# A change to a kernel

A Trainium2 kernel in Tile for eight cores. Each change is traced through the code before it is run; then its result is given, and at the end why.

## The inputs

From the reference program:

~~~python
D_MODEL = 1024
BATCH = 1
SEQ = 512
DEPTH = 1
ATTN_HEADS = 8
HEAD_DIM = 64
ATTN_WIDTH = ATTN_HEADS * HEAD_DIM
LRU_WIDTH = D_MODEL - ATTN_WIDTH
LRU_BLOCKS = 8
LRU_BLOCK_DIM = LRU_WIDTH // LRU_BLOCKS
MIX_WIDTH = ATTN_WIDTH + LRU_WIDTH
IN_WIDTH = 4 * ATTN_WIDTH + 2 * LRU_WIDTH
MOBA_BLOCK = 256
MOBA_TOPK = 3
QUERY_CHUNK = 8
CONV_WIDTH = 4
LRU_C = 8.0
ROPE_THETA = 10000.0
EPS = 1e-6
kernel_name = "hymba_moba_rglru_block"
_drawn_inputs = setup_float32
def setup_float32(seed: int = 0) -> dict:
    key = jax.random.key(0)
    ks = jax.random.split(key, 20)
    f32 = jnp.float32
    nrm = lambda k, shape, s: jax.random.normal(k, shape, f32) * s
    u = jax.random.uniform(ks[13], (DEPTH, LRU_WIDTH), f32, 0.9, 0.999)
    a0 = u ** (1.0 / LRU_C)
    lru_lambda = jnp.log(a0) - jnp.log1p(-a0)
    return {
        "x": nrm(ks[0], (BATCH, SEQ, D_MODEL), 1.0),
        "c": nrm(ks[1], (BATCH, D_MODEL), 1.0),
        "w_mod": nrm(ks[2], (DEPTH, D_MODEL, 3 * D_MODEL), 0.5 * D_MODEL ** -0.5),
        "b_mod": nrm(ks[3], (DEPTH, 3 * D_MODEL), 0.01),
        "norm_gain": 1.0 + nrm(ks[4], (DEPTH, D_MODEL), 0.02),
        "w_in": nrm(ks[5], (DEPTH, D_MODEL, IN_WIDTH), D_MODEL ** -0.5),
        "conv_w": nrm(ks[6], (DEPTH, CONV_WIDTH, LRU_WIDTH), CONV_WIDTH ** -0.5),
        "conv_b": nrm(ks[7], (DEPTH, LRU_WIDTH), 0.01),
        "w_rgate": nrm(ks[8], (DEPTH, LRU_BLOCKS, LRU_BLOCK_DIM, LRU_BLOCK_DIM), LRU_BLOCK_DIM ** -0.5),
        "b_rgate": nrm(ks[9], (DEPTH, LRU_BLOCKS, LRU_BLOCK_DIM), 0.01),
        "w_igate": nrm(ks[10], (DEPTH, LRU_BLOCKS, LRU_BLOCK_DIM, LRU_BLOCK_DIM), LRU_BLOCK_DIM ** -0.5),
        "b_igate": nrm(ks[11], (DEPTH, LRU_BLOCKS, LRU_BLOCK_DIM), 0.01),
        "lru_lambda": lru_lambda,
        "attn_out_gain": 1.0 + nrm(ks[14], (DEPTH, ATTN_WIDTH), 0.02),
        "lru_out_gain": 1.0 + nrm(ks[15], (DEPTH, LRU_WIDTH), 0.02),
        "w_out": nrm(ks[16], (DEPTH, MIX_WIDTH, D_MODEL), MIX_WIDTH ** -0.5),
        "final_gain": 1.0 + nrm(ks[17], (D_MODEL,), 0.02),
    }
def setup_float32(seed=0):
    import zlib
    import numpy as np
    out = dict(_drawn_inputs(seed))
    spreads = {}
    factors = {'b_mod': 6.109,
     'norm_gain': 8.0,
     'conv_b': 8.0,
     'w_rgate': 2.699,
     'b_rgate': 64.0,
     'b_igate': 64.0,
     'attn_out_gain': 34.192,
     'lru_out_gain': 32.214,
     'final_gain': 8.583}
    for name, (base, spread) in spreads.items():
        noise = np.random.default_rng([zlib.crc32(name.encode()), seed]).standard_normal(out[name].shape)
        drawn = base * np.exp(spread * noise) if base else spread * noise
        out[name] = __import__('jax').numpy.asarray(drawn.astype(out[name].dtype))
    for name, factor in factors.items():
        out[name] = (out[name] * factor).astype(out[name].dtype)
    return out
def setup_inputs():
    return {k: jnp.asarray(v).astype(jnp.bfloat16) for k, v in setup_float32(0).items()}
~~~

## The kernel

This version passes the check below.

~~~python
import math
import numpy as np
from concourse import mybir, bass
from concourse.libnrt import PhysicalAddress, logical_to_physical_core_id
from concourse.replica_groups import get_dma_mask_from_physical
F = mybir.dt.float32
B = mybir.dt.bfloat16
H = mybir.dt.float16
A = mybir.AluOpType
AF = mybir.ActivationFunctionType
AX = mybir.AxisListType
ET = mybir.EngineType
ALL = ("core_a", "core_b", "hbm")
GROUPS = [list(range(8))]
def input_shard_spec():
    return {
        "conv_w": (None, None, ALL),
        "conv_b": (None, ALL),
        "w_rgate": (None, ALL, None, None),
        "b_rgate": (None, ALL, None),
        "w_igate": (None, ALL, None, None),
        "b_igate": (None, ALL, None),
        "lru_lambda": (None, ALL),
        "attn_out_gain": (None, ALL),
        "lru_out_gain": (None, ALL),
    }
def rope_table():
    pos = np.arange(512, dtype=np.float32)
    inv = 10000.0 ** (-np.arange(0, 64, 2, dtype=np.float32) / 64)
    ang = (pos[:, None] * inv[None, :].astype(np.float32)).T
    c, s = np.cos(ang), np.sin(ang)
    t = np.stack([np.concatenate([c, c, c, c]), np.concatenate([s, -s, s, -s])], 1)
    return np.ascontiguousarray(t.reshape(128, 1024)).astype(np.float16)
def kernel(tc, ins, outs):
    nc = tc.nc
    v, s, g, t, sp = nc.vector, nc.scalar, nc.gpsimd, nc.tensor, nc.sync
    out = outs[0]
    with (
        tc.sbuf_pool(name="sb", bufs=1) as pool,
        tc.tile_pool(name="ps", bufs=8, space=bass.MemoryType.PSUM) as pp,
        tc.manual_schedule(engines={ET.PE, ET.Activation, ET.DVE, ET.Pool, ET.SP}),
    ):
        def T(name, shape, dt):
            return pool.tile(shape, dt, name=name)
        def P(name, shape, dt=F):
            return pp.tile(shape, dt, name=name, tag="b")
        x = [T(f"x{j}", [128, 1024], B) for j in range(4)]
        sm = T("sm", [32, 128], B)
        prm = T("prm", [8, 64], B)
        prm2 = T("prm2", [2, 64], B)
        bg = T("bg", [8, 128], B)
        wm = T("wm", [128, 8, 256], B)
        wg1 = T("wxv", [128, 8, 2, 64], B)
        wg2 = T("wqk", [128, 8, 2, 64], B)
        wg3 = T("wzz", [128, 8, 2, 64], B)
        rope = T("rope", [128, 2, 512], H)
        rt = nc.inline_tensor(rope_table())
        wmg = T("wmg", [128, 8, 128], B)
        wgb = T("wgb", [128, 2, 128], B)
        xres = T("xres", [128, 2, 256], B)
        fgb = T("fgb", [128, 256], B)
        wo = T("wo", [128, 8, 1024], B)
        mod = T("mod", [128, 2], F)
        def wload(w, i, grp):
            sp.dma_start(
                out=w[:, :, i, :],
                in_=ins["w_in"][0, :, bass.ds(pid * 64 + grp * 512, 64)].rearrange("(k p) c -> p k c", p=128),
            )
        pid = sp.partition_id()
        def xload(e, j):
            e.dma_start(out=x[j][:], in_=ins["x"][0, j * 128:(j + 1) * 128, :])
        xload(s, 0)
        s.dma_start(out=sm[0:8, :], in_=ins["c"][0].rearrange("(k p) -> k p", p=128))
        xload(s, 1)
        xload(sp, 2)
        s.preload_act_table_set("natural_log_exp_and_others")
        sp.dma_start(out=wm[:], in_=ins["w_mod"][0, :, bass.ds(pid * 256, 256)].rearrange("(k p) c -> p k c", p=128))
        xload(sp, 3)
        wload(wg1, 0, 4)
        wload(wg1, 1, 2)
        sp.dma_start(out=prm[0:4, :], in_=ins["conv_w"][0])
        sp.dma_start(out=prm[4:5, :], in_=ins["conv_b"][:, :])
        sp.dma_start(out=prm[5:6, :], in_=ins["b_rgate"][0])
        sp.dma_start(out=prm[6:7, :], in_=ins["b_igate"][0])
        sp.dma_start(out=prm[7:8, :], in_=ins["lru_lambda"][:, :])
        big = [T(f"big{q}", [128, 8, 256], B) for q in range(2)]
        ones = T("ones", [128, 512], B)
        ident = T("ident", [128, 128], B)
        identh = T("identh", [128, 128], H)
        perm = T("perm", [128, 128], H)
        maskq = T("maskq", [128, 128], B)
        maskk = T("maskk", [128, 128], B)
        zer = T("zer", [128, 128], B)
        istk = T("istk", [128, 64], H)
        half2 = T("half2", [128, 2], B)
        onesf = T("onesf", [32, 64], F)
        mixs = [T(f"mixs{q}", [128, 8, 18], F) for q in range(2)]
        pair = T("pair", [128, 128], F)
        eps = T("eps", [128, 1], F)
        one1 = T("one1", [128, 1], F)
        lnh = T("lnh", [128, 1], F)
        tiny = T("tiny", [128, 1], F)
        mhalf = T("mhalf", [128, 1], F)
        v1 = T("v1", [128, 4, 128], B)
        xl = T("xl", [64, 515], B)
        NEG = -1.0e30
        v.memset(ones[:], 1.0)
        v.memset(zer[:], 0.0)
        g.affine_select(ident[:], ones[:, 0:128], [[-1, 128]], A.is_equal, 0.0, base=0, channel_multiplier=1)
        g.dma_start(out=sm[8:16, :], in_=ins["norm_gain"][0].rearrange("(k p) -> k p", p=128))
        g.dma_start(out=sm[16:32, :], in_=ins["b_mod"][0, 0:2048].rearrange("(k p) -> k p", p=128))
        v.memset(mhalf[:], -0.5)
        v.memset(eps[:], 1e-6)
        v.memset(one1[:], 1.0)
        v.memset(tiny[:], 1e-24)
        v.memset(lnh[:], math.log(0.5))
        v.memset(wgb[:], 0.0)
        v.memset(xl[:, 0:3], 0.0)
        v.memset(v1[:, :, 64:128], 1.0)
        qT = T("qT", [128, 512], H)
        kT = T("kT", [128, 512], H)
        v.memset(qT[64:128, :], 0.0)
        v.memset(kT[64:128, :], 0.0)
        v.memset(half2[:], 0.0)
        v.memset(half2[0:64, 0:1], 1.0)
        v.memset(half2[64:128, 1:2], 1.0)
        v.memset(onesf[:], 1.0)
        v.tensor_copy(identh[:], ident[:])
        pv = perm[:].rearrange("p (a b c) -> p a b c", a=2, b=2)
        iv = ident[:].rearrange("p (a b c) -> p a b c", a=2, b=2)
        for b in range(2):
            v.tensor_copy(pv[:, :, b, :], iv[:, :, 1 - b, :])
        v.tensor_tensor(istk[:], ident[:, 0:64], ident[:, 64:128], A.add)
        v.tensor_tensor(pair[:].rearrange("p (a b) -> p a b", a=4), istk[:, None, 0:32].to_broadcast([128, 4, 32]),
                        istk[:, None, 32:64].to_broadcast([128, 4, 32]), A.add)
        g.affine_select(maskq[:], zer[:], [[-1, 128]], A.is_ge, NEG, base=0, channel_multiplier=1)
        g.affine_select(maskk[:], zer[:], [[1, 128]], A.is_ge, NEG, base=0, channel_multiplier=-1)
        def warm(n, w=128):
            p = P("warm", [128, w])
            for _ in range(n):
                t.matmul(p[:], ones[:, 0:128], ones[:, 0:w], start=True, stop=True)
        xT = T("xT", [128, 8, 512], H)
        hT = T("hT", [128, 8, 512], H)
        ssA = T("ssA", [128, 4], F)
        ssB = T("ssB", [128, 4], F)
        ssx = T("ssx", [128, 4], F)
        rstd = T("rstd", [128, 4], F)
        junkA = T("junkA", [128, 512], B)
        junkB = T("junkB", [128, 512], B)
        tps, dgs = {}, {}
        cf = T("cf", [128, 8], F)
        ce = T("ce", [128, 8], F)
        cd1 = T("cd1", [128, 8], F)
        cr = T("cr", [128, 8], F)
        cact = T("cact", [128, 8], H)
        smt = T("smt", [128, 32], F)
        pm = T("pm", [128, 8], F)
        def sq(j):
            c = slice(j, j + 1)
            s.activation(junkA[:], x[j][:, 0:512], AF.Square, accum_out=ssA[:, c])
            v.scalar_tensor_tensor(junkB[:], x[j][:, 512:1024], 1.0, x[j][:, 512:1024], A.mult, A.mult, accum_out=ssB[:, c])
        def ss(j):
            c = slice(j, j + 1)
            v.tensor_scalar(ssx[:, c], ssA[:, c], ssB[:, c], 1024e-6, A.add, A.add)
            g.tensor_tensor(rstd[:, c], ssx[:, c], mhalf[:], A.pow)
        def dg(j):
            dgs[j] = T(f"dg{j}", [128, 128], H)
            v.tensor_scalar(dgs[j][:], ident[:], rstd[:, j:j + 1], 32.0, A.mult, A.mult)
        def xt(j):
            for h in range(2):
                tps[j, h] = P(f"xp{j}{h}", [128, 4, 128])
                for k in range(4):
                    kk = h * 4 + k
                    t.matmul(tps[j, h][:, k, :], x[j][:, kk * 128:(kk + 1) * 128], dgs[j][:], start=(k == 0), stop=(k == 3), skip_group_check=True)
        def xe(j, h, e):
            (e.copy if e is s else e.tensor_copy)(xT[:, 4 * h:4 * h + 4, j * 128:(j + 1) * 128], tps[j, h][:])
        modx = T("modx", [128, 8, 2], F)
        mod_exchange = tc.collective(replica_groups=GROUPS, shared_outs=[modx[:]], sems=1, stream="mod")
        mcc = mod_exchange.__enter__()
        def gate_rows(i, h):
            g.dma_start(out=wgb[h * 64:(h + 1) * 64, i, h * 64:(h + 1) * 64], in_=ins[("w_rgate", "w_igate")[i]][0, 0])
        cT_p = P("cT", [128, 8], B)
        gate_rows(0, 0)
        gate_rows(0, 1)
        warm(18)
        t.transpose(cT_p[:], sm[0:8, :], ident[0:8, 0:8])
        smt_p = P("smtp", [128, 32], B)
        warm(12)
        sq(0)
        v.tensor_scalar(cf[:], cT_p[:], -80.0, None, A.max)
        s.activation(ce[:], cf[:], AF.Exp, scale=-1.0)
        ss(0)
        sq(1)
        v.tensor_scalar(cd1[:], ce[:], 1.0, None, A.add)
        dg(0)
        gate_rows(1, 0)
        xt(0)
        warm(6)
        ss(1)
        v.reciprocal(cr[:], cd1[:])
        sq(2)
        v.tensor_tensor(cact[:], cf[:], cr[:], A.mult)
        dg(1)
        gate_rows(1, 1)
        xt(1)
        warm(3)
        v.memset(prm2[0:1, 0:1], 0.0)
        xe(0, 0, s)
        xe(0, 1, s)
        ss(2)
        mod_p = P("modp", [128, 2])
        for m in range(2):
            for k in range(8):
                t.matmul(mod_p[:, m:m + 1], wm[:, k, m * 128:(m + 1) * 128], cact[:, k:k + 1], start=(k == 0), stop=(k == 7), skip_group_check=True)
        v.tensor_copy(mod[:], mod_p[:])
        mcc.remote_dma_broadcast_einops(modx[:], mod[:], remote_sem=mcc.sems[0], repeat="R p f -> S p R f")
        mcc.wait_inc(mcc.sems[0], 16, acquire=[modx[:]])
        mod_exchange.__exit__(None, None, None)
        t.transpose(smt_p[:], sm[:], ident[0:32, 0:32])
        dg(2)
        xt(2)
        warm(8)
        v.tensor_copy(smt[:], smt_p[:])
        xe(1, 0, s)
        sq(3)
        xe(1, 1, s)
        ss(3)
        pm_p = P("pmp", [128, 8])
        cd = T("cd", [64, 4, 64], B)
        sp.dma_start(out=prm2[0:1, :], in_=ins["attn_out_gain"][:, :])
        wload(wg2, 0, 0)
        wload(wg2, 1, 1)
        sp.dma_start(out=rope[:].rearrange("p b c -> p (b c)"), in_=rt[:])
        wload(wg3, 0, 3)
        wload(wg3, 1, 5)
        sp.dma_start(out=prm2[1:2, :], in_=ins["lru_out_gain"][:, :])
        sp.dma_start(out=bg[:], in_=ins["b_mod"][0, 2048:3072].rearrange("(k p) -> k p", p=128))
        sp.dma_start(out=wmg[:], in_=ins["w_mod"][0, :, bass.ds(pid * 128 + 2048, 128)].rearrange("(k p) c -> p k c", p=128))
        for r in range(0, 8, 2):
            for h in range(2):
                sp.dma_start(
                    out=wo[h * 64:(h + 1) * 64, r:r + 2, :],
                    in_=ins["w_out"][0, h * 512 + r * 64:h * 512 + (r + 2) * 64, :].rearrange("(r p) c -> p r c", p=64),
                )
        for w in range(4):
            for q in range(2):
                sp.dma_start(out=xres[w * 32:(w + 1) * 32, q, :], in_=ins["x"][0, bass.ds(pid * 32 + q * 256, 32), w * 256:(w + 1) * 256])
            sp.dma_start(out=fgb[w * 32:(w + 1) * 32, :], in_=ins["final_gain"][None, w * 256:(w + 1) * 256].to_broadcast([32, 256]))
        lam = pm[:, 7:8]
        lab = T("lab", [128, 1], F)
        lex = T("lex", [128, 1], F)
        lln = T("lln", [128, 1], F)
        lmx = T("lmx", [128, 1], F)
        spl = T("spl", [128, 1], F)
        c4 = T("c4", [128, 1], F)
        hb = T("hb", [128, 2], F)
        g5 = T("g5", [128, 1], F)
        mm = T("mm", [128, 16], F)
        G = T("G", [128, 8], F)
        halves = [slice(0, 256), slice(256, 512)]
        v.tensor_tensor(mm[:], modx[:].rearrange("p r f -> p (r f)"), smt[:, 16:32], A.add)
        v.scalar_tensor_tensor(G[:], mm[:, 8:16], 1.0, smt[:, 8:16], A.add, A.mult)
        def modulate(e, ks, eng):
            for k in ks:
                if eng is s:
                    s.activation(hT[:, k, halves[e]], xT[:, k, halves[e]], AF.Identity, scale=G[:, k:k + 1], bias=mm[:, k:k + 1])
                else:
                    eng.tensor_scalar(hT[:, k, halves[e]], xT[:, k, halves[e]], G[:, k:k + 1], mm[:, k:k + 1], A.mult, A.add)
        banks = {}
        for name, shape, dt in (
            ("xv0", [128, 256], F), ("qk0", [128, 256], F), ("xv1", [128, 256], F), ("qk1", [128, 256], F),
            ("cp", [128, 256], F), ("gnp", [128, 2], F), ("qrp0", [64, 256], F), ("krp0", [128, 256], F),
            ("zz", [128, 512], F), ("gp0", [128, 256], F), ("gp1", [128, 256], F), ("S1", [128, 256], F),
            ("S0", [128, 128], F), ("vtp", [128, 4, 64], B), ("qrp1", [64, 256], F), ("krp1", [128, 256], F),
            ("OT1", [128, 256], F), ("ST1", [128, 2, 128], F), ("ST0", [128, 1, 128], F), ("S3", [128, 512], F),
            ("S2", [128, 384], F), ("ST3", [128, 4, 128], F), ("ST2", [128, 3, 128], F), ("gtp", [128, 1], F),
            ("bcp1", [128, 32], F), ("OT0", [128, 256], F), ("ssp0", [32, 8, 2], F), ("bgT", [128, 8], B),
            ("gbp", [128, 2, 128], F), ("wrm", [128, 512], F), ("bcp0", [128, 32], F), ("Y0", [128, 256], F),
            ("fp0", [128, 1], F), ("ssp1", [32, 8, 2], F), ("Y1", [128, 256], F), ("fp1", [128, 1], F),
        ):
            banks[name] = P(name, shape, dt)
        def proj(p, w, ks=range(8), c=slice(0, 512)):
            wf = w[:].rearrange("p k a b -> p k (a b)")
            for k in ks:
                t.matmul(p[:], wf[:, k, :], hT[:, k, c], start=(k == 0), stop=(k == 7))
        def keep(n, w=512):
            for _ in range(n):
                t.matmul(banks["wrm"][:, 0:w], ones[:, 0:128], ones[:, 0:w], start=True, stop=True)
        lo, hi = slice(0, 64), slice(64, 128)
        mA = [T(f"mA{e}", [128, 256], H) for e in range(2)]
        mB = [T(f"mB{e}", [128, 256], H) for e in range(2)]
        th = T("th", [128, 2, 256], F)
        L = T("L", [128, 256], F)
        aa = T("aa", [128, 256], F)
        a2 = T("a2", [128, 256], F)
        tt = T("tt", [128, 256], F)
        gx = T("gx", [128, 256], B)
        ww = T("ww", [128, 256], F)
        vT = T("vT", [64, 512], B)
        xc = T("xc", [128, 256], B)
        gsb = T("gsb", [128, 1], F)
        gx8 = T("gx8", [128, 8, 1], F)
        thz = T("thz", [128, 512], F)
        sz = [T(f"sz{e}", [128, 256], B) for e in range(2)]
        lw = T("lw", [128, 256], F)
        nn = T("nn", [128, 256], B)
        u = T("u", [128, 256], B)
        ah = [T(f"ah{e}", [128, 256], F) for e in range(2)]
        rec = [T(f"rec{e}", [64, 256], F) for e in range(2)]
        lrc = [T(f"lrc{e}", [64, 256], F) for e in range(2)]
        sqm = [T(f"sqm{e}", [128, 256], B) for e in range(2)]
        mrs = [T(f"mrs{e}", [128, 8, 18], F) for e in range(2)]
        PTs, Ds = {}, {}
        def ropev(e):
            v.tensor_tensor(mA[e][:], banks[f"qk{e}"][:], rope[:, 0, halves[e]], A.mult)
            v.tensor_tensor(mB[e][:], banks[f"qk{e}"][:], rope[:, 1, halves[e]], A.mult)
        def ropep(e):
            qp, kp = banks[f"qrp{e}"], banks[f"krp{e}"]
            for i, (a, b) in enumerate(((identh, mA[e]), (perm, mB[e]))):
                t.matmul(qp[:], a[:, 0:64], b[:], start=(i == 0), stop=(i == 1), skip_group_check=True)
                t.matmul(kp[64:128, :], a[:, 64:128], b[:], start=(i == 0), stop=(i == 1), skip_group_check=True)
        def ropee(e):
            s.copy(qT[0:64, halves[e]], banks[f"qrp{e}"][:])
            v.tensor_copy(kT[0:64, halves[e]], banks[f"krp{e}"][64:128, :])
        def smm(j):
            n = (j + 1) * 128
            S = banks[f"S{j}"]
            t.matmul(S[:], qT[:, j * 128:n], kT[:, 0:n], start=True, stop=False)
            t.matmul(S[:, j * 128:n], ident[:], maskq[:], start=False, stop=True)
        def dmx(j, e):
            mx = T(f"mx{j}", [128, 1], F)
            v.reduce_max(mx[:], banks[f"S{j}"][:], AX.X)
            Ds[j] = T(f"D{j}", [128, 128], B)
            e.tensor_scalar(Ds[j][:], ident[:], mx[:], -1.0, A.mult, A.mult)
        def stmm(j):
            n = (j + 1) * 128
            ST = banks[f"ST{j}"]
            for i in range(j + 1):
                t.matmul(ST[:, i, :], kT[:, i * 128:(i + 1) * 128], qT[:, j * 128:n], start=(i == 0), stop=False, skip_group_check=True)
            t.matmul(ST[:, j, :], ident[:], maskk[:], start=False, stop=False, skip_group_check=True)
        def stm(j):
            t.matmul(banks[f"ST{j}"][:], ones[:, 0:128], Ds[j][:, None, :].to_broadcast([128, j + 1, 128]), start=False, stop=True, skip_group_check=True)
        def ex(j):
            PTs[j] = T(f"PT{j}", [128, j + 1, 128], B)
            s.activation(PTs[j][:], banks[f"ST{j}"][:], AF.Exp, scale=0.125)
        def omm(j):
            c = slice((j % 2) * 128, (j % 2) * 128 + 128)
            for i in range(j + 1):
                t.matmul(banks[f"OT{j // 2}"][:, c], v1[:, i, :], PTs[j][:, i, :], start=(i == 0), stop=(i == j), skip_group_check=True)
        def lnl(e):
            s.activation(lrc[e][:], banks[f"OT{e}"][64:128, :], AF.Ln)
        def recl(e):
            s.activation(rec[e][:], lrc[e][:], AF.Exp, scale=-1.0)
        def norml(e):
            v.tensor_tensor(ah[e][lo, :], banks[f"OT{e}"][0:64, :], rec[e][:], A.mult)
        def mixed(e):
            v.scalar_tensor_tensor(mixs[e][:].bitcast(B)[:, :, 0:32], ah[e][:].rearrange("p (a b) -> p a b", a=8), g5[:],
                                   sz[e][:].rearrange("p (a b) -> p a b", a=8), A.mult, A.mult)
        def square(e):
            s.activation(sqm[e][:], ah[e][:], AF.Square)
        def scan(e):
            p = slice(e * 64, e * 64 + 64)
            v.tensor_tensor_scan(ah[e][hi, :], aa[p, :], u[p, :], 0.0 if e == 0 else ah[0][hi, 255:256], A.mult, A.add)
        def stat(e):
            for d in range(8):
                t.matmul(banks[f"ssp{e}"][:, d, :], sqm[e][:, d * 32:(d + 1) * 32], half2[:], start=True, stop=True, skip_group_check=True)
        modulate(0, (3, 6), g)
        modulate(0, (0, 1), v)
        dg(3)
        xt(3)
        warm(2)
        xe(2, 0, s)
        xe(2, 1, s)
        modulate(0, (2, 4, 5, 7), v)
        proj(banks["xv0"], wg1, c=halves[0])
        for h in range(2):
            t.matmul(pm_p[h * 64:(h + 1) * 64, :], prm[:], ident[0:8, 0:8], start=True, stop=True, skip_group_check=True)
        xe(3, 0, s)
        xe(3, 1, v)
        s.copy(xl[:, 3:259], banks["xv0"][0:64, :])
        modulate(1, (3, 6), g)
        modulate(1, (2, 5), s)
        modulate(1, (0, 1), v)
        v.tensor_copy(pm[:], pm_p[:])
        v.scalar_tensor_tensor(lab[:], lam, -1.0, lam, A.mult, A.max)
        modulate(1, (4, 7), v)
        s.activation(lex[:], lab[:], AF.Exp, scale=-1.0)
        s.activation(lln[:], lex[:], AF.Ln, bias=one1[:])
        s.preload_act_table_set("exp_and_others")
        for k in range(4):
            g.tensor_scalar(cd[:, k, :], ident[0:64, 0:64], pm[0:64, k:k + 1], None, A.mult)
        for q in range(2):
            g.memset(mixs[q][:, :, 16:18], 0.0)
        g.memset(big[0][:], 0.0)
        proj(banks["qk0"], wg2, c=halves[0])
        proj(banks["xv1"], wg1, c=halves[1])
        s.copy(xl[:, 259:515], banks["xv1"][0:64, :])
        ropev(0)
        ropep(0)
        proj(banks["qk1"], wg2, c=halves[1])
        ropee(0)
        v.tensor_scalar(lmx[:], lam, -1.0, 0.0, A.mult, A.max)
        v.tensor_tensor(spl[:], lln[:], lmx[:], A.add)
        v.tensor_scalar(c4[:], spl[:], 4.0, None, A.mult)
        v.tensor_scalar(hb[:], pm[:, 5:7], 0.5, None, A.mult)
        cp = banks["cp"]
        for k in range(4):
            for h in range(2):
                t.matmul(cp[h * 64:(h + 1) * 64, :], cd[:, k, :], xl[:, k + 256 * h:k + 256 * h + 256], start=(k == 0), stop=(k == 3), skip_group_check=True)
        gn_p = banks["gnp"]
        for h in range(2):
            t.matmul(gn_p[h * 64:(h + 1) * 64, :], prm2[:], ident[0:2, 0:2], start=True, stop=True, skip_group_check=True)
        s.copy(vT[:, 0:256], banks["xv0"][64:128, :])
        s.copy(vT[:, 256:512], banks["xv1"][64:128, :])
        ropev(1)
        s.activation(xc[:], cp[:], AF.Identity, bias=pm[:, 4:5])
        smm(1)
        smm(0)
        ropep(1)
        gp = [banks["gp0"], banks["gp1"]]
        for i in range(2):
            t.matmul(gp[i][:], wgb[:, i, :], xc[:], start=True, stop=True)
        proj(banks["zz"], wg3, range(0, 2))
        ropee(1)
        s.activation(th[:, 0, :], gp[0][:], AF.Tanh, scale=0.5, bias=hb[:, 0:1])
        s.activation(th[:, 1, :], gp[1][:], AF.Tanh, scale=0.5, bias=hb[:, 1:2])
        dmx(1, v)
        v.tensor_scalar(L[:], th[:, 0, :], 1.0, c4[:], A.add, A.mult)
        dmx(0, v)
        g.memset(big[1][:], 0.0)
        s.activation(tt[:], L[:], AF.Tanh)
        s.activation(a2[:], L[:], AF.Exp, scale=-2.0)
        s.activation(aa[:], L[:], AF.Exp, scale=-1.0)
        proj(banks["zz"], wg3, range(2, 5))
        stmm(1)
        stm(1)
        stmm(0)
        stm(0)
        ex(1)
        ex(0)
        proj(banks["zz"], wg3, range(5, 8))
        s.activation(thz[:], banks["zz"][:], AF.Tanh, scale=0.5)
        s.preload_act_table_set("natural_log_exp_and_others")
        smm(3)
        smm(2)
        vt_p = banks["vtp"]
        for j in range(4):
            t.transpose(vt_p[:, j, :], vT[:, j * 128:(j + 1) * 128], ident[0:64, 0:64])
        stmm(3)
        stmm(2)
        for h in range(2):
            v.tensor_scalar(g5[h * 64:(h + 1) * 64, :], gn_p[h * 64:(h + 1) * 64, h:h + 1], 0.5, None, A.mult)
        v.scalar_tensor_tensor(gx[:], th[:, 1, :], 1.0, xc[:], A.add, A.mult)
        v.scalar_tensor_tensor(ww[:], a2[:], 1.0, tt[:], A.add, A.mult)
        dmx(3, v)
        v.tensor_copy(v1[:, :, 0:64], vt_p[:])
        dmx(2, v)
        for k in range(8):
            t.matmul(banks["gtp"][:], wmg[:, k, :], cact[:, k:k + 1], start=(k == 0), stop=(k == 7))
        stm(3)
        omm(1)
        omm(0)
        stm(2)
        s.activation(lw[:], ww[:], AF.Ln, bias=tiny[:])
        ex(3)
        s.activation(nn[:], lw[:], AF.Exp, scale=0.5, bias=lnh[:])
        ex(2)
        lnl(0)
        recl(0)
        v.scalar_tensor_tensor(sz[0][:], thz[:, 0:256], 1.0, banks["zz"][:, 0:256], A.add, A.mult)
        v.tensor_copy(gsb[:], banks["gtp"][:])
        v.scalar_tensor_tensor(sz[1][:], thz[:, 256:512], 1.0, banks["zz"][:, 256:512], A.add, A.mult)
        v.tensor_tensor(u[:], nn[:], gx[:], A.mult)
        cc = tc.collective(replica_groups=GROUPS, shared_outs=[gx8[:], mrs[0][:], mrs[1][:]], sems=3, stream="mix")
        mc = cc.__enter__()
        mc.remote_dma_broadcast_einops(gx8[:], gsb[:], remote_sem=mc.sems[0], repeat="R p f -> S p R f")
        mc.wait_inc(mc.sems[0], 16, acquire=[gx8[:]])
        scan(0)
        t.transpose(banks["bgT"][:], bg[:], ident[0:8, 0:8])
        gcol = T("gcol", [128, 8], H)
        gbc = T("gbc", [128, 256], H)
        omm(3)
        omm(2)
        keep(3)
        norml(0)
        scan(1)
        v.tensor_tensor(gcol[:], gx8[:, :, 0], banks["bgT"][:], A.add)
        for q in range(2):
            for w in range(4):
                t.matmul(banks["gbp"][w * 32:(w + 1) * 32, q, :], gcol[:, w * 2 + q:w * 2 + q + 1].to_broadcast([128, 32]), identh[:], start=(q == 0), stop=(q == 1), skip_group_check=True)
        lnl(1)
        square(0)
        recl(1)
        mixed(0)
        stat(0)
        norml(1)
        v.tensor_copy(mixs[0][0:32, :, 16:18], banks["ssp0"][:])
        mc.remote_dma_broadcast_einops(mrs[0][:], mixs[0][:], remote_sem=mc.sems[1], rearrange="R p S f -> S p R f")
        keep(2)
        square(1)
        s.copy(gbc[:].rearrange("p (a b) -> p a b", a=2), banks["gbp"][:])
        mixed(1)
        stat(1)
        v.tensor_copy(mixs[1][0:32, :, 16:18], banks["ssp1"][:])
        mc.remote_dma_broadcast_einops(mrs[1][:], mixs[1][:], remote_sem=mc.sems[2], rearrange="R p S f -> S p R f")
        mc.wait_inc(mc.sems[1], 16, acquire=[mrs[0][:]])
        mc.wait_inc(mc.sems[2], 16, acquire=[mrs[1][:]])
        cc.__exit__(None, None, None)
        st = [T(f"st{q}", [32, 2], F) for q in range(2)]
        rs = [T(f"rs{q}", [32, 2], F) for q in range(2)]
        D2 = [T(f"E{q}", [32, 2, 32], F) for q in range(2)]
        bc = [T(f"bc{q}", [128, 32], H) for q in range(2)]
        ms = [T(f"ms{q}", [128, 8, 32], B) for q in range(2)]
        z1 = [T(f"z1{q}", [128, 256], F) for q in range(2)]
        z2 = [T(f"z2{q}", [128, 256], F) for q in range(2)]
        zf = [T(f"zf{q}", [128, 256], F) for q in range(2)]
        o = [T(f"o{q}", [128, 256], B) for q in range(2)]
        fss = [T(f"fss{q}", [128, 1], F) for q in range(2)]
        fr = [T(f"fr{q}", [128, 1], F) for q in range(2)]
        fr2 = [T(f"fr2{q}", [128, 1], F) for q in range(2)]
        def scale_rows(q):
            v.tensor_reduce(st[q][:], mrs[q][0:32, :, 16:18].rearrange("p r f -> p f r"), AX.X, A.add)
            s.activation(rs[q][:], st[q][:], AF.Ln, scale=1.0 / 512, bias=eps[0:32, :])
            v.tensor_tensor(D2[q][:], istk[0:32, None, 0:32].to_broadcast([32, 2, 32]), rs[q][:, :, None].to_broadcast([32, 2, 32]), A.mult)
        def spread(q):
            for h in range(2):
                t.matmul(banks[f"bcp{q}"][h * 64:(h + 1) * 64, :], onesf[:], D2[q][:, h, :], start=True, stop=True, skip_group_check=True)
            s.activation(bc[q][:], banks[f"bcp{q}"][:], AF.Exp, scale=-0.5)
        def scaled(q):
            v.tensor_tensor(ms[q][:], mrs[q][:].bitcast(B)[:, :, 0:32], bc[q][:, None, :].to_broadcast([128, 8, 32]), A.mult)
        def outproj(q, rr):
            for r in rr:
                for w in range(4):
                    t.matmul(banks[f"Y{q}"][w * 32:(w + 1) * 32, :], ms[q][:, r, :], wo[:, r, w * 256:(w + 1) * 256], start=(r == 0), stop=(r == 7), skip_group_check=True)
        def gated(q):
            v.tensor_tensor(z1[q][:], banks[f"Y{q}"][:], gbc[:], A.mult)
        def resid(q):
            v.tensor_tensor(z2[q][:], z1[q][:], xres[:, q, :], A.add)
        def gained(q):
            v.tensor_tensor(zf[q][:], z2[q][:], fgb[:], A.mult)
        def final(q):
            s.activation(junkA[:, 0:256], z2[q][:], AF.Square, accum_out=fss[q][:])
            t.matmul(banks[f"fp{q}"][:], pair[:], fss[q][:], start=True, stop=True)
            s.activation(fr[q][:], banks[f"fp{q}"][:], AF.Ln, scale=1.0 / 1024, bias=eps[:])
            s.activation(fr2[q][:], fr[q][:], AF.Exp, scale=-0.5)
        scale_rows(0)
        keep(2)
        spread(0)
        scaled(0)
        keep(1)
        scale_rows(1)
        outproj(0, range(0, 4))
        spread(1)
        outproj(0, range(4, 8))
        scaled(1)
        gated(0)
        outproj(1, range(8))
        resid(0)
        gained(0)
        final(0)
        gated(1)
        resid(1)
        v.tensor_scalar(o[0][:], zf[0][:], fr2[0][:], None, A.mult)
        gained(1)
        final(1)
        v.tensor_scalar(o[1][:], zf[1][:], fr2[1][:], None, A.mult)
        with tc.collective(replica_groups=GROUPS, shared_outs=[big[0][:], big[1][:]], sems=2, stream="out") as cc:
            for arm in tc.SwitchCoreId([ET.Pool], n=128):
                rank = arm.logical % 8
                base = arm.logical - rank
                phys = [logical_to_physical_core_id(base + r, arm.node_id_4) for r in range(8)]
                root = PhysicalAddress.from_phys(phys[0], node_id=arm.node_id_4)
                masks = [get_dma_mask_from_physical(p, phys[0]) for p in phys]
                for q in range(2):
                    cc.remote_dma(big[q][:, rank, :], o[q][:], remote_sem=cc.sems[q], pid=root.pnc, routing_id=root.rid, dma_engine_mask=masks[rank])
                if rank == 0:
                    total = sum(bin(m).count("1") for m in masks)
                    for q in range(2):
                        cc.wait_inc(cc.sems[q], total, acquire=[big[q][:]])
        ov = out[0].rearrange("(q r t) (w c) -> q w t r c", r=8, q=2, w=4)
        for q in range(2):
            for w in range(4):
                (sp if w % 2 == 0 else s).dma_start(out=ov[q, w], in_=big[q][w * 32:(w + 1) * 32])
~~~

## The check

Each version is built for the chip and then run in the instruction-level simulator with its race detector on. The run must end, and the outputs must be finite and agree with the reference within bounds. A version can fail by a data race, a semaphore race, a deadlock, NaN or inf, wrong values, a read of memory that it has not written, or a refusal by the build. The simulator fills memory that was never written with NaN and refuses most reads of bytes that still belong to an earlier tile. Tile gives a tile its slot at its first write; tiles of one tag take their slots in the order in which the code first writes them, while other ready work may be reordered; a deadlock over slots is found when the kernel is built.

## Change 1, to the kernel above

~~~diff
--- before.py
+++ after.py
@@ -46,8 +46,9 @@
             return pp.tile(shape, dt, name=name, tag="b")
         x = [T(f"x{j}", [128, 1024], B) for j in range(4)]
         sm = T("sm", [32, 128], B)
-        prm = T("prm", [8, 64], B)
+        prm = T("prm", [7, 64], B)
         prm2 = T("prm2", [2, 64], B)
+        lamr = T("lamr", [1, 64], B)
         bg = T("bg", [8, 128], B)
         wm = T("wm", [128, 8, 256], B)
         wg1 = T("wxv", [128, 8, 2, 64], B)
@@ -73,16 +74,12 @@
         s.dma_start(out=sm[0:8, :], in_=ins["c"][0].rearrange("(k p) -> k p", p=128))
         xload(s, 1)
         xload(sp, 2)
+        sp.dma_start(out=lamr[:], in_=ins["lru_lambda"][:, :])
         s.preload_act_table_set("natural_log_exp_and_others")
         sp.dma_start(out=wm[:], in_=ins["w_mod"][0, :, bass.ds(pid * 256, 256)].rearrange("(k p) c -> p k c", p=128))
         xload(sp, 3)
         wload(wg1, 0, 4)
         wload(wg1, 1, 2)
-        sp.dma_start(out=prm[0:4, :], in_=ins["conv_w"][0])
-        sp.dma_start(out=prm[4:5, :], in_=ins["conv_b"][:, :])
-        sp.dma_start(out=prm[5:6, :], in_=ins["b_rgate"][0])
-        sp.dma_start(out=prm[6:7, :], in_=ins["b_igate"][0])
-        sp.dma_start(out=prm[7:8, :], in_=ins["lru_lambda"][:, :])
         big = [T(f"big{q}", [128, 8, 256], B) for q in range(2)]
         ones = T("ones", [128, 512], B)
         ident = T("ident", [128, 128], B)
@@ -154,7 +151,7 @@
         cr = T("cr", [128, 8], F)
         cact = T("cact", [128, 8], H)
         smt = T("smt", [128, 32], F)
-        pm = T("pm", [128, 8], F)
+        pm = T("pm", [128, 7], F)
         def sq(j):
             c = slice(j, j + 1)
             s.activation(junkA[:], x[j][:, 0:512], AF.Square, accum_out=ssA[:, c])
@@ -179,6 +176,16 @@
         mcc = mod_exchange.__enter__()
         def gate_rows(i, h):
             g.dma_start(out=wgb[h * 64:(h + 1) * 64, i, h * 64:(h + 1) * 64], in_=ins[("w_rgate", "w_igate")[i]][0, 0])
+        lam_p = P("lamp", [128, 1])
+        lam = T("lam", [128, 1], F)
+        lab = T("lab", [128, 1], F)
+        lex = T("lex", [128, 1], F)
+        lln = T("lln", [128, 1], F)
+        lmx = T("lmx", [128, 1], F)
+        spl = T("spl", [128, 1], F)
+        c4 = T("c4", [128, 1], F)
+        hb = T("hb", [128, 2], F)
+        g5 = T("g5", [128, 1], F)
         cT_p = P("cT", [128, 8], B)
         gate_rows(0, 0)
         gate_rows(0, 1)
@@ -194,16 +201,21 @@
         v.tensor_scalar(cd1[:], ce[:], 1.0, None, A.add)
         dg(0)
         gate_rows(1, 0)
+        for h in range(2):
+            t.matmul(lam_p[h * 64:(h + 1) * 64, :], lamr[:], ident[0:1, 0:1], start=True, stop=True, skip_group_check=True)
         xt(0)
         warm(6)
         ss(1)
         v.reciprocal(cr[:], cd1[:])
+        v.tensor_copy(lam[:], lam_p[:])
+        v.tensor_tensor(cact[:], cf[:], cr[:], A.mult)
+        v.scalar_tensor_tensor(lab[:], lam[:], -1.0, lam[:], A.mult, A.max)
+        v.tensor_scalar(lmx[:], lam[:], -1.0, 0.0, A.mult, A.max)
         sq(2)
-        v.tensor_tensor(cact[:], cf[:], cr[:], A.mult)
+        s.activation(lex[:], lab[:], AF.Exp, scale=-1.0)
+        s.activation(lln[:], lex[:], AF.Ln, bias=one1[:])
         dg(1)
         gate_rows(1, 1)
-        xt(1)
-        warm(3)
         v.memset(prm2[0:1, 0:1], 0.0)
         xe(0, 0, s)
         xe(0, 1, s)
@@ -212,25 +224,31 @@
         for m in range(2):
             for k in range(8):
                 t.matmul(mod_p[:, m:m + 1], wm[:, k, m * 128:(m + 1) * 128], cact[:, k:k + 1], start=(k == 0), stop=(k == 7), skip_group_check=True)
+        xt(1)
+        t.transpose(smt_p[:], sm[:], ident[0:32, 0:32])
+        warm(6)
         v.tensor_copy(mod[:], mod_p[:])
         mcc.remote_dma_broadcast_einops(modx[:], mod[:], remote_sem=mcc.sems[0], repeat="R p f -> S p R f")
-        mcc.wait_inc(mcc.sems[0], 16, acquire=[modx[:]])
-        mod_exchange.__exit__(None, None, None)
-        t.transpose(smt_p[:], sm[:], ident[0:32, 0:32])
         dg(2)
         xt(2)
         warm(8)
+        sq(3)
         v.tensor_copy(smt[:], smt_p[:])
         xe(1, 0, s)
-        sq(3)
         xe(1, 1, s)
         ss(3)
-        pm_p = P("pmp", [128, 8])
+        mcc.wait_inc(mcc.sems[0], 16, acquire=[modx[:]])
+        mod_exchange.__exit__(None, None, None)
+        pm_p = P("pmp", [128, 7])
         cd = T("cd", [64, 4, 64], B)
         sp.dma_start(out=prm2[0:1, :], in_=ins["attn_out_gain"][:, :])
         wload(wg2, 0, 0)
         wload(wg2, 1, 1)
         sp.dma_start(out=rope[:].rearrange("p b c -> p (b c)"), in_=rt[:])
+        sp.dma_start(out=prm[0:4, :], in_=ins["conv_w"][0])
+        sp.dma_start(out=prm[4:5, :], in_=ins["conv_b"][:, :])
+        sp.dma_start(out=prm[5:6, :], in_=ins["b_rgate"][0])
+        sp.dma_start(out=prm[6:7, :], in_=ins["b_igate"][0])
         wload(wg3, 0, 3)
         wload(wg3, 1, 5)
         sp.dma_start(out=prm2[1:2, :], in_=ins["lru_out_gain"][:, :])
@@ -246,15 +264,6 @@
             for q in range(2):
                 sp.dma_start(out=xres[w * 32:(w + 1) * 32, q, :], in_=ins["x"][0, bass.ds(pid * 32 + q * 256, 32), w * 256:(w + 1) * 256])
             sp.dma_start(out=fgb[w * 32:(w + 1) * 32, :], in_=ins["final_gain"][None, w * 256:(w + 1) * 256].to_broadcast([32, 256]))
-        lam = pm[:, 7:8]
-        lab = T("lab", [128, 1], F)
-        lex = T("lex", [128, 1], F)
-        lln = T("lln", [128, 1], F)
-        lmx = T("lmx", [128, 1], F)
-        spl = T("spl", [128, 1], F)
-        c4 = T("c4", [128, 1], F)
-        hb = T("hb", [128, 2], F)
-        g5 = T("g5", [128, 1], F)
         mm = T("mm", [128, 16], F)
         G = T("G", [128, 8], F)
         halves = [slice(0, 256), slice(256, 512)]
@@ -302,6 +311,7 @@
         gx8 = T("gx8", [128, 8, 1], F)
         thz = T("thz", [128, 512], F)
         sz = [T(f"sz{e}", [128, 256], B) for e in range(2)]
+        szg = T("szg", [128, 256], B)
         lw = T("lw", [128, 256], F)
         nn = T("nn", [128, 256], B)
         u = T("u", [128, 256], B)
@@ -365,44 +375,39 @@
             for d in range(8):
                 t.matmul(banks[f"ssp{e}"][:, d, :], sqm[e][:, d * 32:(d + 1) * 32], half2[:], start=True, stop=True, skip_group_check=True)
         modulate(0, (3, 6), g)
-        modulate(0, (0, 1), v)
+        modulate(0, (0, 1, 2), v)
         dg(3)
+        proj(banks["xv0"], wg1, range(0, 4), c=halves[0])
         xt(3)
-        warm(2)
         xe(2, 0, s)
         xe(2, 1, s)
-        modulate(0, (2, 4, 5, 7), v)
-        proj(banks["xv0"], wg1, c=halves[0])
-        for h in range(2):
-            t.matmul(pm_p[h * 64:(h + 1) * 64, :], prm[:], ident[0:8, 0:8], start=True, stop=True, skip_group_check=True)
+        modulate(0, (4, 5, 7), v)
+        proj(banks["xv0"], wg1, range(4, 8), c=halves[0])
         xe(3, 0, s)
-        xe(3, 1, v)
-        s.copy(xl[:, 3:259], banks["xv0"][0:64, :])
+        xe(3, 1, s)
         modulate(1, (3, 6), g)
         modulate(1, (2, 5), s)
-        modulate(1, (0, 1), v)
+        modulate(1, (0, 1, 4, 7), v)
+        s.copy(xl[:, 3:259], banks["xv0"][0:64, :])
+        s.preload_act_table_set("exp_and_others")
+        proj(banks["qk0"], wg2, c=halves[0])
+        for h in range(2):
+            t.matmul(pm_p[h * 64:(h + 1) * 64, :], prm[:], ident[0:7, 0:7], start=True, stop=True, skip_group_check=True)
         v.tensor_copy(pm[:], pm_p[:])
-        v.scalar_tensor_tensor(lab[:], lam, -1.0, lam, A.mult, A.max)
-        modulate(1, (4, 7), v)
-        s.activation(lex[:], lab[:], AF.Exp, scale=-1.0)
-        s.activation(lln[:], lex[:], AF.Ln, bias=one1[:])
-        s.preload_act_table_set("exp_and_others")
+        v.tensor_tensor(spl[:], lln[:], lmx[:], A.add)
+        v.tensor_scalar(c4[:], spl[:], 4.0, None, A.mult)
+        v.tensor_scalar(hb[:], pm[:, 5:7], 0.5, None, A.mult)
         for k in range(4):
             g.tensor_scalar(cd[:, k, :], ident[0:64, 0:64], pm[0:64, k:k + 1], None, A.mult)
         for q in range(2):
             g.memset(mixs[q][:, :, 16:18], 0.0)
         g.memset(big[0][:], 0.0)
-        proj(banks["qk0"], wg2, c=halves[0])
         proj(banks["xv1"], wg1, c=halves[1])
         s.copy(xl[:, 259:515], banks["xv1"][0:64, :])
         ropev(0)
         ropep(0)
         proj(banks["qk1"], wg2, c=halves[1])
         ropee(0)
-        v.tensor_scalar(lmx[:], lam, -1.0, 0.0, A.mult, A.max)
-        v.tensor_tensor(spl[:], lln[:], lmx[:], A.add)
-        v.tensor_scalar(c4[:], spl[:], 4.0, None, A.mult)
-        v.tensor_scalar(hb[:], pm[:, 5:7], 0.5, None, A.mult)
         cp = banks["cp"]
         for k in range(4):
             for h in range(2):
@@ -474,6 +479,7 @@
         cc = tc.collective(replica_groups=GROUPS, shared_outs=[gx8[:], mrs[0][:], mrs[1][:]], sems=3, stream="mix")
         mc = cc.__enter__()
         mc.remote_dma_broadcast_einops(gx8[:], gsb[:], remote_sem=mc.sems[0], repeat="R p f -> S p R f")
+        g.tensor_scalar(szg[:], sz[0][:], g5[:], None, A.mult)
         mc.wait_inc(mc.sems[0], 16, acquire=[gx8[:]])
         scan(0)
         t.transpose(banks["bgT"][:], bg[:], ident[0:8, 0:8])
@@ -481,27 +487,28 @@
         gbc = T("gbc", [128, 256], H)
         omm(3)
         omm(2)
-        keep(3)
         norml(0)
         scan(1)
+        lnl(1)
+        recl(1)
+        square(0)
+        keep(4)
+        stat(0)
+        norml(1)
+        g.tensor_tensor(mixs[0][:].bitcast(B)[:, :, 0:32], ah[0][:].rearrange("p (a b) -> p a b", a=8),
+                        szg[:].rearrange("p (a b) -> p a b", a=8), A.mult)
+        v.tensor_copy(mixs[0][0:32, :, 16:18], banks["ssp0"][:])
+        mc.remote_dma_broadcast_einops(mrs[0][:], mixs[0][:], remote_sem=mc.sems[1], rearrange="R p S f -> S p R f")
+        square(1)
+        mixed(1)
         v.tensor_tensor(gcol[:], gx8[:, :, 0], banks["bgT"][:], A.add)
+        keep(1)
+        stat(1)
+        v.tensor_copy(mixs[1][0:32, :, 16:18], banks["ssp1"][:])
         for q in range(2):
             for w in range(4):
                 t.matmul(banks["gbp"][w * 32:(w + 1) * 32, q, :], gcol[:, w * 2 + q:w * 2 + q + 1].to_broadcast([128, 32]), identh[:], start=(q == 0), stop=(q == 1), skip_group_check=True)
-        lnl(1)
-        square(0)
-        recl(1)
-        mixed(0)
-        stat(0)
-        norml(1)
-        v.tensor_copy(mixs[0][0:32, :, 16:18], banks["ssp0"][:])
-        mc.remote_dma_broadcast_einops(mrs[0][:], mixs[0][:], remote_sem=mc.sems[1], rearrange="R p S f -> S p R f")
-        keep(2)
-        square(1)
         s.copy(gbc[:].rearrange("p (a b) -> p a b", a=2), banks["gbp"][:])
-        mixed(1)
-        stat(1)
-        v.tensor_copy(mixs[1][0:32, :, 16:18], banks["ssp1"][:])
         mc.remote_dma_broadcast_einops(mrs[1][:], mixs[1][:], remote_sem=mc.sems[2], rearrange="R p S f -> S p R f")
         mc.wait_inc(mc.sems[1], 16, acquire=[mrs[0][:]])
         mc.wait_inc(mc.sems[2], 16, acquire=[mrs[1][:]])
~~~

### Trace

1. The diff, in order.
 - `prm` becomes [7, 64] and `lamr` [1, 64] is new. The `lru_lambda` load moves early on SP into `lamr`; the other four `prm` loads move behind `rope`.
 - `pm` becomes [128, 7]. `lam_p` (PSUM, tag "b") and `lam` are new; `lab`…`g5` are declared earlier.
 - Two K=1 matmuls fill `lam_p`. `lam`, `lab`, `lmx`, `lex` and `lln` are computed early.
 - `xt(1)` and the `smt_p` transpose move after the `mod_p` matmuls; `warm` counts change; the `modx` wait and exit move later.
 - `xv0` is projected as k 0–3 and 4–7 around `xt(3)`. `xe(3,1)` goes to ACT, the table preload moves, and `pm_p` follows `qk0`.
 - `szg` is new on Pool. Pool does the q=0 mix; `gcol`/`gbp` move later; `keep` counts change.

2. `lamr`: the sharded `lru_lambda` is [1, 64] per core, and the DMA fills all of it. `t.matmul(lam_p[h*64:(h+1)*64, :], lamr[:], ident[0:1, 0:1], ...)` has K=1, M=64, N=1, bf16 inputs and fp32 output. Does the second `start=True` destroy the first half? The Trainium skill's PSUM page says that the first matmul's flag clears bits, not data, in the quadrants written. The halves are quadrants 0–1 and 2–3, so both values remain. `v.tensor_copy(lam[:], lam_p[:])` reads 128 written rows.

3. The λ chain: `lab` = max(-λ, λ) and `lmx` = max(-λ, 0) come from `lam`; then `lex` = Exp(-lab) and `lln` = Ln(lex + 1), with `one1` memset earlier. Is the right table active? `natural_log_exp_and_others` was preloaded, and the preload of `exp_and_others` now stands after the xl copy, later on ACT than `lln`. `spl` reads `lln` and `lmx` afterwards. The formula is the former one.

4. `prm` with 7 rows: loads cover 0:4, 4:5, 5:6 and 6:7. The matmul uses `ident[0:7, 0:7]` into `pm_p` [128, 7]. Remaining readers take columns 0–3, 4:5 and 5:7; no reader of column 7 is left. The copy to `pm` precedes `hb`, the four `cd` operations on Pool and `xc`. No stale name is read.

5. Early engine order, as a possible cycle. PE runs `cT_p`, warm, `lam_p`, `xt(0)`, warm, `mod_p`, `xt(1)`, `smt_p`, warm, `xt(2)`. DVE runs `cf`, ss(0), `cd1`, dg(0), ss(1), `cr`, `lam`, `cact`, `lab`, `lmx`, sq(2), dg(1), and so on. `lam` needs PE work before `mod_p`, and `mod_p` needs `cact`, produced on DVE without later PE work. ACT's `lex` needs `lab`; DVE's ss(2) needs ACT's sq(2), issued before `lex`. `xt(1)` needs dg(1), which needs Pool's pow from ss(1). Every dependency points backwards in the text, so no cycle forms.

6. PSUM tag "b" has eight slots; live tiles are counted in first-write order. At `xp01`, even with both early warm tiles counted, the live tiles are at most warm, `cT`, warm, `lam_p`, `xp00`, `xp01`: six.
 After xe(0) come `mod_p`, `xp10`, `xp11`, `smt_p`, warm. `mod` frees `mod_p`; `xp20`, `xp21` and warm bring the count to six or seven. `smt` and xe(1) then free three.
 `xv0`, `xp20`, `xp21`, `xp30`, `xp31` make five. Then `xv0`, `qk0`, `pm_p`; later `xv0`, `xv1`, `qrp0`, `krp0`, `qk1`.
 The tight point is `gnp`, `S1`, `S0`, `qrp1`, `krp1`, `gp0`, `gp1`, `zz`: exactly eight. Is something extra alive there? `lam_p` and `pm_p` were last read long before, `xv0`/`xv1` end with the `vT` copies, and `cp` ends with `xc`. Eight fits; `ropee(1)` and the Tanh reads free four before `ST1`.
 In the tail, `OT0`, `bgT`, `OT1`, `wrm`, `ssp0`, `ssp1`, `gbp` make at most seven, and norml(0) has already ended `OT0`. No slot waits on later code.

7. The delayed `modx` wait: between broadcast and wait come dg(2), xt(2), sq(3), xe(1) and ss(3). None reads `modx` or rewrites `mod`. Pool's pow in ss(3) depends only on local x data, and the core's own broadcast is already issued, so peers are not held in a cycle. `mm` reads `modx` after `wait_inc(..., acquire=[modx[:]])`. The increment stays 16 on one semaphore. `smt` is copied before `mm` and `G`; `sm` rows 8–31 come from Pool DMAs issued earlier.

8. The `xv0` split: are all `hT` blocks written? For half 0, Pool has 3 and 6; DVE has 0, 1, 2, then 4, 5, 7. The first call reads 0–3, the second 4–7, with start at k=0 and stop at k=7. `xt(3)` writes its own two banks, so `first_mm` there cannot clear the bits of `xv0`. Half 1: Pool 3, 6; ACT 2, 5; DVE 0, 1, 4, 7, all after xe(2) and xe(3). The xl copy reads the finished bank and precedes the `cp` matmuls.

9. The Pool mix: `szg` = `sz[0]`·`g5`; both inputs are written on DVE before the "mix" collective opens. The Pool instruction sits between broadcast and wait and touches none of `gsb`, `gx8` or the semaphore. `g.tensor_tensor(mixs[0][:].bitcast(B)[:, :, 0:32], ah[0]..., szg...)` has only SBUF operands, so the ban on PSUM for GpSimd holds. Shapes are [128, 8, 32] on all three. The extra bf16 rounding of `szg` is about 0.4 percent at most.

10. Are `ah[0]` and `mixs[0]` complete? norml(0) writes rows 0–63 and scan(0) rows 64–127, both earlier. Mix columns are bytes 0–63 of each 72-byte group; statistics fill fp32 columns 16:18. These do not overlap, and the memset supplied rows 32–127. The broadcast reads the whole tile after both writers, and Tile orders tracked accesses across engines.

11. Remaining tail: ACT runs lnl(1), recl(1), square(0), square(1); norml(1) needs only recl(1), and square(1) needs norml(1) and scan(1). stat(0) follows square(0) on data. `gcol` still comes after the `gx8` wait, and `gbp` is written before the `gbc` copy. Semaphores 1 and 2 keep one broadcast each and their waits of 16.

12. New SBUF is about 0.7 KiB per partition, too small to need a sum. The riskiest new access is Pool's write into `mixs[0]` under the remote broadcast; the broadcast stands after it and reads the same tracked tile. No fault was found, so the forecast is a pass, with residual doubt about unseen collective internals.

Verdict before the run: it passes the check (chance of passing: 88 in 100).

### Result

The version passed the check.

## Why change 1 passed

A near version read memory that it had not written, or went out of bounds:

~~~text
concourse.bass_interp.WorkerFailure: Worker process crashed during simulation: 1 (exit code 1), 2 (exit code 1), 3 (exit code 1), 4 (exit code 1), 5 (exit code 1), 6 (exit code 1), 8 (exit code 1)
Worker 1 raised RuntimeError: Attempt to read data for sbuf tensor hT_190 (id: 51) accessed memory that's uninitialized
(The other workers' errors are in this exception's `raised`, and on stderr.)
~~~

From that version to this one:

~~~diff
--- before.py
+++ after.py
@@ -376,5 +376,5 @@
                 t.matmul(banks[f"ssp{e}"][:, d, :], sqm[e][:, d * 32:(d + 1) * 32], half2[:], start=True, stop=True, skip_group_check=True)
         modulate(0, (3, 6), g)
-        modulate(0, (0, 1), v)
+        modulate(0, (0, 1, 2), v)
         dg(3)
         proj(banks["xv0"], wg1, range(0, 4), c=halves[0])
@@ -382,5 +382,5 @@
         xe(2, 0, s)
         xe(2, 1, s)
-        modulate(0, (2, 4, 5, 7), v)
+        modulate(0, (4, 5, 7), v)
         proj(banks["xv0"], wg1, range(4, 8), c=halves[0])
         xe(3, 0, s)
~~~

The place where the near version broke is the split of the `xv0` projection. `proj(banks["xv0"], wg1, range(0, 4), c=halves[0])` makes PE read `hT` blocks 0, 1, 2 and 3 of half 0. Before it the code writes 3 and 6 by `modulate(0, (3, 6), g)`, and 0, 1 and 2 by `modulate(0, (0, 1, 2), v)`. So all four blocks have a writer ahead of the read in the code, and Tile can make PE wait for them. Blocks 4, 5 and 7 come from `modulate(0, (4, 5, 7), v)` and 6 from Pool, all ahead of `range(4, 8)`.

In the near version the first DVE call named only `(0, 1)`; block 2 stood in `modulate(0, (2, 4, 5, 7), v)`, after the first projection. No write of block 2 preceded its read, so no wait could cover it, and the message names `hT_190` as uninitialized. The message does not name the block; the code does, as block 2 is the only one of blocks 0 to 3 with no write ahead of the first projection there.

The deciding rule is in the code and the message: a tile region that a matmul reads needs its write ahead of that read in the traced code.

On a chip. No chip run of this version is shown, and a pass in the simulator leaves that open.

The trace in hindsight. Step 8 decided it: it listed the writers of half 0 and matched them to the two calls, "the first call reads 0–3, the second 4–7". The near version lacked the write of block 2 ahead of the first call.

Step 1 is wrong in one detail: the `smt_p` transpose already stood after the `mod_p` matmuls, and the change moves it earlier, ahead of the copy to `mod`. The build and the run bear out the findings on the eight PSUM slots in step 6, the later `modx` wait in step 7 and the Pool mix in steps 9 and 10, as far as they test them. Step 12 left open "unseen collective internals"; steps 7 and 11 touch on them, and the run showed no fault there. Step 12 also named the Pool write as the riskiest access, while the near failure sat in the projection split.

To carry over. When a contraction loop is split and its first part moved earlier, list every block index that the first part reads and find the write of each ahead of it in the code.
